# A change to a kernel

A Trainium2 kernel in Tile. Each change is traced through the code before it is run; then its result is given, and at the end why.

## The inputs

From the reference program:

~~~python
D_MODEL = 1024
BATCH = 1
SEQ = 512
DEPTH = 1
D_MIX = 2 * D_MODEL
D_ML = D_MIX // 2
N_ML_HEADS = 4
ML_HEAD_DIM = D_ML // N_ML_HEADS
QK_CONV = 4
ML_CHUNK = 128
D_CV = D_MIX - D_ML
CV_KERNEL = 31
N_IN = 2 * D_ML + D_ML + D_ML + 2 * N_ML_HEADS + 2 * D_CV
D_FF = ((8 * D_MODEL // 3 + 127) // 128) * 128
FFN_KERNEL = 3
N_MOD = 6
EPS = 1e-6
DEPTH_2 = 2
CHUNK = 64
Q_BLOCK = 128
N_MIXERS = 2
FOX_HEADS = 16
FOX_HEAD_DIM = D_MODEL // FOX_HEADS
HGRN_EXPAND = 128
HGRN_HEADS = D_MODEL // HGRN_EXPAND
HGRN_HEAD_DIM = HGRN_EXPAND
D_FF_2 = -(-8 * D_MODEL // (3 * 256)) * 256
N_FOX = (DEPTH_2 + 1) // 2
N_HGRN = DEPTH_2 // 2
_drawn_inputs = setup_inputs
def setup_inputs(seed=0):
    out = dict(first_inputs(seed))
    for name, value in second_inputs(seed + 1).items():
        if name != "x":
            out[name + "_2"] = value
    return out
def setup_inputs(seed=0):
    import zlib
    import numpy as np
    out = dict(_drawn_inputs(seed))
    spreads = {}
    factors = {'qk_conv_b': 8.0,
     'igate_b': 200.0,
     'cv_ln_b': 4.023,
     'ffn_conv_b': 3.252,
     'hgrn_gnorm_2': 133.042}
    for name, (base, spread) in spreads.items():
        noise = np.random.default_rng([zlib.crc32(name.encode()), seed]).standard_normal(out[name].shape)
        drawn = base * np.exp(spread * noise) if base else spread * noise
        out[name] = __import__('jax').numpy.asarray(drawn.astype(out[name].dtype))
    for name, factor in factors.items():
        out[name] = (out[name] * factor).astype(out[name].dtype)
    return out
~~~

## The kernel

This version passes the check below. Parts that the changes do not touch are left out, as marked.

~~~python
from contextlib import contextmanager
import numpy as np
import concourse.bass as bass
import concourse.tile as tile
from concourse import mybir
from concourse.masks import make_identity
F32 = mybir.dt.float32
F32R = mybir.dt.float32r
U8 = mybir.dt.uint8
AF = mybir.ActivationFunctionType
ALU = mybir.AluOpType
PSUM = bass.MemoryType.PSUM
T = 512
HALVES = (slice(0, 256), slice(256, 512))
# ... lines 15 to 20 left out
FOXH = 16
# ... lines 22 to 28 left out
PCOL = {}
# ... lines 30 to 45 left out
        blk = w[:, start + g * 256:start + (g + 1) * 256].reshape(2, 4, 128, 256)
# ... lines 47 to 50 left out
def layout(inp):
    g = {k: np.asarray(v) for k, v in inp.items()}
    out = {}
    out["xT"] = np.ascontiguousarray(g["x"][0].reshape(T, KB, 128).transpose(2, 1, 0)).reshape(128, KB * T)
# ... lines 55 to 84 left out
    def ffn(tag, up, down, first, second):
        out["up" + tag] = units(up, [s for j in range(FFB) for s in (first + 128 * j, second + 128 * j)])
        for i, (c0, n) in enumerate(CHUNKS):
            out["dn%s%d" % (tag, i)] = units(down[c0 * 128:(c0 + n) * 128], seq(0, 8))
    ffn("a", g["ffn_up"][0], g["ffn_down"][0], FFB * 128, 0)
    for i, tag in enumerate("bc"):
        ffn(tag, g["ffn_w_in_2"][i], g["ffn_w_out_2"][i], 0, FFB * 128)
    w = g["fox_w_in_2"][0]
    out["wff"] = np.ascontiguousarray(w[:, 3072:].reshape(KB, 128, FOXH).transpose(1, 0, 2)).reshape(128, 8 * FOXH)
# ... lines 94 to 102 left out
class Weights:
# ... lines 104 to 109 left out
    def load(self, upto):
        k = self.k
        while len(self.raw) < min(upto, len(self.src)):
            n, u = self.src[len(self.raw)]
            ap = k.A[n]
            t = k.wp.tile([128, 1024], F32, name="w", tag="w", bufs=k.bufs["w"])[:, 0:ap.shape[2]]
            k.nc.sync.dma_start(t, ap[u])
            self.raw.append(t)
    def split(self, upto):
        k, nc = self.k, self.k.nc
        while self.done < min(upto, len(self.src)):
# ... lines 121 to 123 left out
            wh = k.wp.tile([128, 1024], F32R, name="wh", tag="wh", bufs=k.bufs["wh"])[:, 0:size]
            nc.scalar.copy(wh, raw)
            wl = k.wp.tile([128, 1024], F32R, name="wl", tag="wl", bufs=k.bufs["wl"])[:, 0:size]
            k.V.tensor_sub(wl, raw, wh.bitcast(F32))
            self.ready.append((wh, wl))
# ... lines 129 to 140 left out
    def take(self, n=128, ahead=2, load=True):
# ... lines 142 to 146 left out
        wh, wl = self.ready.pop(0)
        return v(wh), v(wl)
class Blocks:
    def __init__(self, tiles):
        self.tiles = tiles
    def __getitem__(self, at):
        return self.tiles[at[1] // 4][:, at[1] % 4 * 128:at[1] % 4 * 128 + 128]
class Out:
    def __init__(self, k):
        self.k, self.y, self.last = k, [None] * KB, {}
        self.ss = k.blk("ss")
    def square(self, m, hf):
        k = self.k
        c = slice(0, T) if hf is None else HALVES[hf]
        k.square_acc(self.ss[:, c], self.y[m][:, c], m == 0)
    def r(self, hf):
        return self.k.rms(self.ss[:, HALVES[hf]], D)
class Norm:
    def __init__(self, k, g, gn, name=None):
        self.k, self.g, self.gn, self.name = k, g, gn, name
        self.U, self.rb, self.n, self.done = [], {}, [0, 0], set()
        self.ss, self.last, self.box = None, {}, {"r": {}}
    def chain(self, out, hf):
# ... lines 170 to 174 left out
        self.rb[hf] = k.bcast(r)
# ... lines 176 to 184 left out
    def block(self, j, hf):
        k, nc, c = self.k, self.k.nc, HALVES[hf]
        x, s = k.X[j][:, c], self.gn[:, j:j + 1]
        k.residual(x, self.out.y[j][:, c], self.rb[hf], self.g[:, j:j + 1])
        if len(self.U) <= j:
            self.U.append((k.blk("U", F32R), k.blk("U", F32R)))
        hi, lo = self.U[j][0][:, c], self.U[j][1][:, c]
        nc.scalar.activation(hi, x, AF.Copy, scale=s)
        k.V.scalar_tensor_tensor(lo, x, s, hi.bitcast(F32), op0=ALU.mult, op1=ALU.subtract)
        if self.ss is None:
            self.ss = k.blk("ss")
        k.square_acc(self.ss[:, c], x, j == 0)
    def pre(self, hf):
        k, c = self.k, HALVES[hf]
        yield
        r = self.box["r"][hf] = k.rms(self.ss[:, c], D)
        yield
        if "rb" not in self.box:
            self.box["rb"] = k.blk("rb")
        k.nc.scalar.copy(self.box["rb"][:, c], k.bcast(r))
        self.done.add(hf)
    def get(self, kb, hf):
        k = self.k
        while hf not in self.rb:
# ... lines 209 to 211 left out
    def finish(self):
        while len(self.done) < 2:
            self.k.slot()
        if self.name:
            self.k.dump(self.name, self.k.X)
class ModNorm:
    box = None
    def __init__(self, k, g, gain, shift):
        self.k, self.g, self.gain, self.shift = k, g, gain, shift
        self.U, self.rb, self.n, self.ss = [], {}, [0, 0], None
    def chain(self, out, hf):
# ... lines 223 to 226 left out
        rb = k.bcast(r)
        if self.ss is None:
            self.ss = k.blk("ss")
        for j in range(KB):
            x = k.X[j][:, c]
            k.residual(x, out.y[j][:, c], rb, self.g[:, j:j + 1])
            if j == KB - 1:
                last = k.tmp(shape=[128, 256])
                k.nc.scalar.activation(last, x, AF.Square)
            else:
                k.square_acc(self.ss[:, c], x, j == 0)
            yield
        for _ in range(3):
            yield
        r = k.rms(self.ss[:, c], D, [last])
        yield
        rb = k.tmp(shape=[128, 256])
        k.nc.scalar.copy(rb, k.bcast(r))
        self.rb[hf] = rb
    def get(self, kb, hf):
        k, c = self.k, HALVES[hf]
        while hf not in self.rb:
            k.slot()
        while self.n[hf] < min(kb + 2, KB):
            j = self.n[hf]
            t = k.tmp(shape=[128, 256])
            k.V.tensor_mul(t, k.X[j][:, c], self.rb[hf])
            if len(self.U) <= j:
                self.U.append((k.blk("U", F32R), k.blk("U", F32R)))
            hi, lo = self.U[j][0][:, c], self.U[j][1][:, c]
            for o in (hi, t):
                k.nc.scalar.activation(o, t, AF.Identity, scale=self.gain[:, j:j + 1], bias=self.shift[:, j:j + 1])
            k.V.tensor_sub(lo, t, hi.bitcast(F32))
            self.n[hf] += 1
        return self.U[kb]
    def finish(self):
        self.k.dump("x1", self.k.X)
class Final:
    def __init__(self, k, g):
        self.k, self.g = k, g
    def chain(self, out, hf):
# ... lines 268 to 271 left out
        rb = k.bcast(r)
        o = k.out.rearrange("p (k t) -> p k t", k=KB)
        for j in range(KB):
            x = k.X[j][:, c]
            k.residual(x, out.y[j][:, c], rb, self.g[:, j:j + 1])
# ... lines 277 to 279 left out
class Kernel:
# ... lines 281 to 283 left out
        self.V, self.PE = self.nc.vector, self.nc.tensor
        self.load_ahead = 5
        self.posts, self.sides = [], []
        self.waiting = []
# ... lines 288 to 291 left out
    def blk(self, tag, dt=F32, shape=None):
        return self.bp.tile(shape or [128, T], dt, name=tag, tag=tag, bufs=self.bufs[tag])
    def tmp(self, dt=F32, shape=None):
        return self.blk("t", dt, shape)
    def mm(self, shape=None):
        return self.pp.tile(shape or [128, T], F32, name="mm", tag="mm", bufs=4)
    def ax(self, shape=None):
        return self.pp.tile(shape or [128, T], F32, name="ax", tag="ax", bufs=4)
    def small(self, shape, dt=F32, tag="sm", bufs=6):
        return self.sp.tile(shape, dt, name=tag, tag=tag, bufs=bufs)
    def const(self, shape, name, dt=F32):
        return self.cp.tile(shape, dt, name=name, tag=name)
    def p(self, name, i=0, n=1):
        o, _ = PCOL[name]
# ... lines 306 to 323 left out
    def fill(self, gen, late=1000000):
        p = self.tc.cur_priority
        self.tc.cur_priority = p + late
        for _ in gen:
# ... lines 328 to 339 left out
    def mm3(self, ps, lhs, rhs, start, stop):
        (lh, ll), (rh, rl) = lhs, rhs
        mm = self.PE.matmul
        mm(ps, lh, rh, start=start, stop=False)
        mm(ps, lh, rl, start=False, stop=False)
        mm(ps, ll, rh, start=False, stop=stop)
    def unit(self, U, evac, lag=1):
        wh, wl = self.W.take()
        ps = self.mm()
        kb = wh.shape[1]
        for k in range(kb):
            self.mm3(ps, (wh[:, k], wl[:, k]), U[k], k == 0, k == kb - 1)
# ... lines 352 to 355 left out
    def unit_tok(self, U, evac, lag=1, ax=0):
        ws = [self.W.take(256), self.W.take(256)]
        mm = self.PE.matmul
        for tb in range(4):
            ts = slice(tb * 128, (tb + 1) * 128)
            ps = (self.ax if tb < ax else self.mm)([128, 256])
            for k in range(KB):
                wh, wl = ws[k // 4]
                lh, ll = U[k][0][:, ts], U[k][1][:, ts]
                mm(ps, lh, wh[:, k % 4], start=k == 0, stop=False)
                mm(ps, lh, wl[:, k % 4], start=False, stop=False)
                mm(ps, ll, wh[:, k % 4], start=False, stop=k == 7)
# ... lines 368 to 371 left out
    def group(self, n, get, evacs, kb=KB, ahead=1):
        ws = [self.W.take(ahead=n - 1 + ahead if i == 0 else 0, load=i == 0) for i in range(n)]
        pss = [self.mm() for _ in range(n)]
        for k in range(kb):
            U = get(k)
            for (wh, wl), ps in zip(ws, pss):
                self.mm3(ps, (wh[:, k], wl[:, k]), U, k == 0, k == kb - 1)
            if k == kb - 1:
                for ps, ev in zip(pss, evacs):
                    self.post(lambda ps=ps, ev=ev: ev(ps), 0)
            self.slot()
    def group_halves(self, norm, evacs, extra=None, tag="Q"):
        n = len(evacs)
        ws = [self.W.take(ahead=(5 if n == 4 else 3) if i == 0 else 0, load=i == 0) for i in range(4)]
        ws += [self.W.take_blocks(tag) for _ in range(4, n)]
        pss = [self.mm() if i < 4 else self.ax() for i in range(n)]
        for hf, c in enumerate(HALVES):
# ... lines 389 to 393 left out
            for e, (k, i) in enumerate(sorted(((k, i) for k in range(KB) for i in range(n)), key=key)):
                U = norm.get(k, hf)
# ... lines 396 to 403 left out
        for ps, ev in zip(pss, evacs):
            self.post(lambda ps=ps, ev=ev: ev(ps), 0)
        self.slot()
    def tail(self, F, out, evac, nxt, done=4):
        kb, n = len(F), KB - done
        ws = [self.W.take(ahead=n - 1 if i == 0 else 0, load=i == 0) for i in range(n)]
        pss = [self.mm() for _ in range(n)]
        for hf, c in enumerate(HALVES):
            for i, ((wh, wl), ps) in enumerate(zip(ws, pss)):
                for k in range(kb):
                    self.mm3(ps[:, c], (wh[:, k], wl[:, k]), (F[k][0][:, c], F[k][1][:, c]), k == 0, k == kb - 1)
# ... lines 415 to 419 left out
    def tail_all(self, get, out, evac, nxt):
        ws = [self.W.take(ahead=3 if i == 0 else 0, load=i == 0) for i in range(4)]
        F = []
        for hf, c in enumerate(HALVES):
            pss = {}
            def run(i, k):
                (wh, wl), U = ws[i], F[k]
                self.mm3(pss[i][:, c], (wh[:, k], wl[:, k]), (U[0][:, c], U[1][:, c]), k == 0, k == KB - 1)
# ... lines 428 to 430 left out
            if hf == 0:
                for i in range(4):
                    pss[i] = self.mm()
# ... lines 434 to 441 left out
            for i in todo:
                if hf == 0:
                    ws.append(self.W.take_blocks("H"))
                pss[i] = self.mm()
# ... lines 446 to 452 left out
    def col_sums(self, ps, ss, more=()):
        src, n = [ss, *more], ps.shape[1]
        for i, a in enumerate(src):
# ... lines 456 to 462 left out
    def bcast(self, r):
        n = r.shape[1]
        ps = self.ax([128, n * 128])
        for tb in range(n):
            self.PE.transpose(ps[:, tb * 128:(tb + 1) * 128], r[:, tb:tb + 1].to_broadcast([128, 128]), self.ident)
        return ps
    def rms(self, ss, n, more=()):
        tbs = ss.shape[1] // 128
        ps = self.ax([128, tbs, 128])
        self.col_sums(ps, ss, more)
        v = self.small([128, tbs], tag="v")
        self.V.tensor_scalar(v, ps[:, :, 0], 1.0 / n, EPS, op0=ALU.mult, op1=ALU.add)
        return self.rpow(v)
    def square_acc(self, ss, src, first):
        nc = self.nc
        if first:
            nc.scalar.activation(ss, src, AF.Square)
        else:
            sq = self.tmp(shape=list(src.shape))
            nc.scalar.activation(sq, src, AF.Square)
            self.V.tensor_add(ss, ss, sq)
    def hilo(self, src, tag, tag2=None):
        nc = self.nc
        hi, lo = self.blk(tag, F32R), self.blk(tag2 or tag, F32R)
        nc.scalar.copy(hi, src)
        self.V.tensor_sub(lo, src, hi.bitcast(F32))
        return hi, lo
    def setup(self):
        nc = self.nc
        self.par = self.const([128, NP_], "par")
        nc.sync.dma_start(self.par, self.A["par"])
        self.ident = self.const([128, 128], "ident")
        make_identity(nc, self.ident)
        self.identr = self.const([128, 128], "identr", F32R)
        self.V.tensor_copy(self.identr, self.ident)
        self.ones = self.const([128, 128], "ones")
        self.V.memset(self.ones, 1.0)
        self.sel4 = self.const([128, 1], "sel4")
# ... lines 501 to 503 left out
        self.neghalf = self.const([128, 16], "neghalf")
        self.V.memset(self.neghalf, -0.5)
    def load_x(self):
        X = []
        src = self.A["xT"].rearrange("p (k t) -> p k t", k=KB)
        for k in range(KB):
            t = self.blk("X")
            self.nc.sync.dma_start(t, src[:, k])
            X.append(t)
        return X
    def rows_hilo(self, src, tag):
        n = src.shape[0]
        hi, lo = self.blk(tag, F32R, [n, T]), self.blk(tag, F32R, [n, T])
        self.nc.scalar.copy(hi, src)
        self.V.tensor_sub(lo, src, hi.bitcast(F32))
        return hi, lo
    def row_bcast(self, rows, h):
        hi, lo = rows
        n = hi.shape[0]
        ps = self.ax()
        sel = self.identr[0:n, h:h + 1].to_broadcast([n, 128])
        self.PE.matmul(ps, sel, hi, start=True, stop=False)
        self.PE.matmul(ps, sel, lo, start=False, stop=True)
        return ps
    def ada_load(self, j):
        raw = [self.blk("H") for _ in range(4)]
# ... lines 530 to 532 left out
    def gemv(self, get, n):
        ps = self.ax([128, n])
        for k in range(KB):
            o = k % 4 * 32
            self.PE.matmul(ps[o:o + 32], self.cs[:, k:k + 1].to_broadcast([128, 32]), get(k), start=k < 4, stop=k >= 4)
        s = self.tmp(shape=[128, n])
        self.nc.scalar.copy(s, ps)
        return s
    def to_cols(self, s):
        n = s.shape[1] // 128
        ps = self.ax([128, n, 128])
        for i in range(n):
            self.PE.matmul(ps[:, i], s[:, i * 128:(i + 1) * 128], self.sel4.to_broadcast([128, 128]), start=i == 0, stop=i == n - 1)
# ... lines 546 to 567 left out
    def start(self):
        nc = self.nc
        wg = self.blk("wg", shape=[128, 64])
        nc.sync.dma_start(wg, self.A["wgate"])
        X = self.load_x()
# ... lines 573 to 576 left out
        half_c = self.const([128, 8], "half_c")
        self.V.tensor_scalar(half_c, self.p("c", 0, 8), 0.5, None, op0=ALU.mult)
        th = self.const([128, 8], "thc")
        nc.scalar.activation(th, half_c, AF.Tanh)
        self.cs = self.const([128, 8], "cs")
        self.V.scalar_tensor_tensor(self.cs, th, 1.0, half_c, op0=ALU.add, op1=ALU.mult)
# ... lines 583 to 585 left out
        wgh, wgl = self.blk("wgs", F32R, [128, 8, 8]), self.blk("wgs", F32R, [128, 8, 8])
        wgv = wg.rearrange("p (k n) -> p k n", n=8)
        nc.scalar.copy(wgh, wgv)
        self.V.tensor_sub(wgl, wgv, wgh.bitcast(F32))
        rows, ms, U = {}, {}, []
        def sums(j):
            if j < KB:
                rows[j] = self.gemv(lambda k: raws[j][k // 2][:, k % 2 * 256:k % 2 * 256 + 256], 256)
        def gain(j):
            ps = self.to_cols(rows.pop(j))
# ... lines 596 to 600 left out
        def mod(j):
            m, gp = ms[j]
            t, hi = self.tmp(), self.blk("U", F32R)
            nc.scalar.activation(hi, X[j], AF.Identity, scale=gp, bias=m[:, 0:1])
            nc.scalar.activation(t, X[j], AF.Identity, scale=gp, bias=m[:, 0:1])
            ms[j] = t, hi
        def low(j):
            t, hi = ms.pop(j)
            lo = self.blk("U", F32R)
            self.V.tensor_sub(lo, t, hi.bitcast(F32))
            U.append((hi, lo))
        def norm(j):
            if j < KB:
                self.V.tensor_mul(X[j], X[j], rb)
        ss = [self.blk("ss"), self.blk("ss"), self.tmp()]
        for k in range(KB):
            self.square_acc(ss[(k + 1) // 4], X[k], k in (0, 3, 7))
        r = self.rms(ss[0], D, ss[1:])
        rb = self.tmp()
        sums(0)
        nc.scalar.copy(rb, self.bcast(r))
# ... lines 622 to 630 left out
        gates = self.ax([8, T])
        pss = [self.mm() for _ in range(4)] + [self.ax() for _ in range(2)]
        done = [0] * 6
        for s in range(KB):
# ... lines 635 to 641 left out
            elif 1 < s < 5:
                ws.append(self.W.take_blocks("G" if s == 2 else "Y"))
# ... lines 644 to 647 left out
            def run(part):
                for i, k in part:
                    wh, wl = ws[i]
                    self.mm3(pss[i], (wh[:, k], wl[:, k]), U[k], k == 0, k == KB - 1)
# ... lines 652 to 662 left out
            half = len(todo) // 2
            run(todo[:half])
            nextu(2)
            sums(s + 2)
            run(todo[half:])
            nextu(3)
        return U, gates, pss
    def first(self):
# ... lines 671 to 673 left out
        G, Y = [], []
        cvw = self.p("cv_dw_w", 0, 248)
        th_ = {}
        def ev_gt(j):
            def f(ps):
                th_[j] = self.tmp()
                nc.scalar.activation(th_[j], ps, AF.Tanh, scale=0.5)
            return f
        def conv(j):
            y = self.blk("Y")
            nc.scalar.activation(y, G[j], AF.Identity, scale=cvw[:, 240 + j:241 + j], bias=self.p("cv_dw_b", j))
            yield
            for s in range(1, CVK):
                w = (30 - s) * 8 + j
                self.V.scalar_tensor_tensor(y[:, s:], G[j][:, :T - s], cvw[:, w:w + 1], y[:, s:],
                                            op0=ALU.mult, op1=ALU.add)
                yield
            Y.append(y)
            if j == 1:
                ysum.append(self.blk("ss"))
                self.V.tensor_add(ysum[0], Y[0], Y[1])
# ... lines 695 to 697 left out
        mod = self.const([128, 32], "mod")
        fins = []
        def ev_a(j):
            def f(ps):
                g = self.blk("G")
                self.V.scalar_tensor_tensor(g, th_.pop(j), 1.0, ps, op0=ALU.add, op1=ALU.mult)
                G.append(g)
                self.fill(conv(j))
            return f
        for ps, ev in zip(pss, [ev_gt(0), ev_a(0), ev_gt(1), ev_a(1), ev_gt(2), ev_a(2)]):
# ... lines 708 to 710 left out
        for j in range(3, 8):
            self.unit(U, ev_gt(j))
            self.unit(U, ev_a(j))
            if j in (4, 6):
                fins.append(self.ada_part(mod, j // 2 - 2, "H", "H"))
        V = [[self.blk("X") for _ in range(2)] for _ in range(4)]
        H = [None] * 8
        qk, tho = {}, {}
        def ev_qk(h, i):
            def f(ps):
                blk = (i // 2) * 8 + h * 2 + i % 2
                w = lambda j: self.p("qk_conv_w", j * 16 + blk)
                t = self.tmp()
                nc.scalar.activation(t, ps, AF.Identity, scale=w(3), bias=self.p("qk_conv_b", blk))
                for s in range(1, 4):
                    self.V.scalar_tensor_tensor(t[:, s:], ps[:, :T - s], w(3 - s), t[:, s:], op0=ALU.mult, op1=ALU.add)
                q = self.blk("Q")
# ... lines 728 to 730 left out
        def ev_o(i):
            def f(ps):
                tho[i] = self.blk("Q")
                nc.scalar.activation(tho[i], ps, AF.Tanh, scale=0.5)
            return f
        def ev_v(h):
            def f(tb, ps):
                nc.scalar.copy(V[tb][h // 2][:, (h % 2) * 256:(h % 2) * 256 + 256], ps)
            return f
        for h in range(NH):
# ... lines 741 to 745 left out
            self.side(self.ml_head(h, qk, V, tho, H))
# ... lines 747 to 749 left out
        X = self.X = self.load_x()
        def ev_h(n):
            def f(ps):
                mix.y[n] = self.blk("Q")
                nc.scalar.copy(mix.y[n], ps)
            return f
        def getH(k):
            while H[k] is None:
                self.slot()
            return H[k]
        yhl = []
        self.side(self.y_chain(Y, ysum[0], yhl))
# ... lines 762 to 771 left out
        gm = self.const([128, 8], "gm")
        gp2 = self.const([128, 8], "gp2")
        self.gm2 = self.const([128, 8], "gm2")
        nxt = ModNorm(self, gm, gp2, sh2)
        def ev_y(n, ps, hf):
            c = slice(0, T) if hf is None else HALVES[hf]
# ... lines 778 to 785 left out
        def modulation():
            for _ in range(5):
# ... lines 788 to 790 left out
            for _ in range(9):
# ... lines 792 to 800 left out
        def ada_g2(j):
            if j in (5, 7):
                fins.append(self.ada_part(mod, 4 + j // 2, "G", "Q"))
# ... lines 804 to 812 left out
    def gate_chain(self, ps):
        nc = self.nc
        g8 = self.blk("Q", shape=[8, T])
        self.V.tensor_scalar(g8, ps, self.p("gate_b")[0:8], None, op0=ALU.add)
        F = self.blk("Q", shape=[8, T])
# ... lines 818 to 820 left out
        selI = self.ident[0:8, 0:4]
        selF = self.const([8, 4], "selF")
        self.V.tensor_scalar(selF, self.ident[0:8, 4:8], -1.0, None, op0=ALU.mult)
        yield
        psA = self.ax([4, T])
        self.PE.matmul(psA, selI, g8, start=True, stop=False)
        self.PE.matmul(psA, selF, F, start=False, stop=True)
        psF = self.ax([4, T])
        self.PE.matmul(psF, self.ident[0:8, 4:8], F, start=True, stop=True)
        yield
        Ar = self.blk("Q", shape=[4, T])
        self.V.tensor_copy(Ar, psA)
        M = self.blk("Q", shape=[4, T])
        self.V.tensor_tensor_scan(M, Ar, Ar, 0.0, op0=ALU.max, op1=ALU.max)
        mt = self.blk("Q", shape=[4, T])
        self.V.tensor_add(mt, M, psF)
        negM = self.tmp(shape=[4, T])
        self.V.tensor_scalar(negM, M, -1.0, None, op0=ALU.mult)
        self.negM = self.rows_hilo(negM, "rb")
# ... lines 840 to 842 left out
        for tb in range(4):
            ts = slice(tb * 128, (tb + 1) * 128)
            self.PE.matmul(pc[:, 0, tb], Ar[:, ts], self.ident[0:4, 0:4], start=True, stop=True)
            self.PE.matmul(pc[:, 1, tb], mt[:, ts], self.ident[0:4, 0:4], start=True, stop=True)
        yield
        self.acol = self.const([128, 4, 4], "acol")
        self.V.tensor_copy(self.acol, pc[:, 0])
        self.em2 = self.const([128, 4, 4], "em2")
        nc.scalar.activation(self.em2, pc[:, 1], AF.Exp, scale=-2.0)
        self.dump("gates", [Ar, mt])
    def ml_head(self, h, qk, V, tho, H):
# ... lines 854 to 861 left out
        for sb in range(4):
            n = T - sb * 128
            e = self.tmp()
            nc.scalar.activation(e[:, :n], nb[:, sb * 128:], AF.Exp, bias=self.acol[:, sb, h:h + 1])
            nc.gpsimd.affine_select(out=e[:, 0:128], in_=e[:, 0:128], pattern=[[1, 128]],
                                    compare_op=ALU.is_ge, fill=0.0, base=0, channel_multiplier=-1)
            E.append(e)
        def scores(sb):
            n = T - sb * 128
# ... lines 871 to 875 left out
        def mul(sb, s):
            n = T - sb * 128
# ... lines 878 to 888 left out
        ds = self.tmp()
# ... lines 890 to 895 left out
        ssq = self.tmp()
        for e in range(2):
            ps = self.ax()
            c0 = (h % 2) * 256 + e * 128
            for sb in range(4):
                self.PE.matmul(ps[:, sb * 128:], V[sb][h // 2][:, c0:c0 + 128], E[sb][:, :T - sb * 128],
                               start=sb == 0, stop=sb == 3)
            num.append(ps)
            if e:
                yield
                sq = self.tmp()
# ... lines 907 to 918 left out
        self.V.tensor_scalar(d2, d2, EPS, None, op0=ALU.mult)
# ... lines 920 to 924 left out
        rb = self.bcast(r)
        yield
        rbs = self.tmp()
        nc.scalar.copy(rbs, rb)
        hn = []
        for e in range(2):
            t = self.tmp()
# ... lines 932 to 935 left out
        for e in range(2):
# ... lines 937 to 940 left out
            H[hb] = self.hilo(t, "H")
    def y_chain(self, Y, ys, out):
        nc = self.nc
        for _ in range(3):
# ... lines 945 to 947 left out
        vs = self.blk("ss")
        for j in range(8):
            yield
            self.V.scalar_tensor_tensor(Y[j], mu, -1.0 / D, Y[j], op0=ALU.mult, op1=ALU.add)
            if j < 7:
                self.square_acc(vs, Y[j], j == 0)
            else:
                sq = self.tmp()
                nc.scalar.activation(sq, Y[j], AF.Square)
# ... lines 957 to 959 left out
        rb = self.blk("rb")
        nc.scalar.copy(rb, self.bcast(r))
        for j in range(8):
            yield
            t = self.tmp()
            self.V.scalar_tensor_tensor(t, Y[j], self.p("cv_ln_g", j), rb, op0=ALU.mult, op1=ALU.mult)
            nc.scalar.activation(t, t, AF.Silu, bias=self.p("cv_ln_b", j))
            self.dump("y%d" % j, [t])
            out.append(self.hilo(t, "G", "Y"))
    def cum_logsig(self, out, x, n):
        nc = self.nc
        a = self.tmp(shape=[n, T])
# ... lines 972 to 976 left out
        b = self.tmp(shape=[n, T])
        self.V.scalar_tensor_tensor(b, x, 0.0, a, op0=ALU.min, op1=ALU.subtract)
        for tb in range(4):
            ts = slice(tb * 128, (tb + 1) * 128)
# ... lines 981 to 983 left out
    def residual(self, x, y, rb, g):
        t = self.tmp(shape=list(x.shape))
        self.V.tensor_mul(t, y, rb)
        self.V.scalar_tensor_tensor(x, t, g, x, op0=ALU.mult, op1=ALU.add)
    def ffn(self, norm, nxt, beside=lambda j: None):
# ... lines 989 to 993 left out
        def ev_g(j):
            def f(ps):
                s_[j] = s = self.tmp()
                if box is None:
                    t = self.ffn_conv(ps, FFB + j)
                else:
                    t = self.tmp()
                    self.V.tensor_mul(t, ps, box["rb"])
                nc.scalar.activation(s, t, AF.Silu)
                if box is not None:
                    self.V.tensor_mul(s, s, box["rb"])
            return f
        def ev_u(j, F):
            def f(ps):
# ... lines 1008 to 1010 left out
                F.append(self.hilo(s, "H"))
            return f
        def ev_d(ci, m, ps, hf=None):
            c = slice(0, T) if hf is None else HALVES[hf]
            if ci == 0:
                acc[m] = self.blk("Y")
                nc.scalar.copy(acc[m], ps)
# ... lines 1018 to 1021 left out
        for ci, (c0, n) in enumerate(CHUNKS):
            F = []
            js = list(range(c0, c0 + n))
            if ci == 0:
                m = 3
                self.group_halves(norm, [e for j in range(m) for e in (ev_g(j), ev_u(j, F))], tag="H" if box is None else "G")
# ... lines 1028 to 1035 left out
                return F[k]
            ev = lambda m: lambda ps, ci=ci: ev_d(ci, m, ps)
            self.group(2, getF, [ev(0), ev(1)], kb=n)
            last = ci == len(CHUNKS) - 1
            for m in range(2, 4 if last else 8):
                self.unit(F, ev(m))
            if last:
                self.tail(F, out, lambda m, ps, hf: ev_d(ci, m, ps, hf), nxt)
    def ffn_conv(self, ps, b):
        nc = self.nc
        t = self.tmp()
        w = lambda i: self.p("ffn_conv_w", i * 44 + b)
        nc.scalar.activation(t, ps, AF.Identity, scale=w(2), bias=self.p("ffn_conv_b", b))
        for s in (1, 2):
            self.V.scalar_tensor_tensor(t[:, s:], ps[:, :T - s], w(2 - s), t[:, s:], op0=ALU.mult, op1=ALU.add)
        return t
    def gains(self, layer, i):
        return self.p("norm_gains", (layer * 4 + i) * 8, 8)
    def proj_out(self, O, nxt):
        out = Out(self)
        def ev(m, ps, hf=None):
            c = slice(0, T) if hf is None else HALVES[hf]
            if out.y[m] is None:
                out.y[m] = self.blk("Y")
            self.nc.scalar.copy(out.y[m][:, c], ps[:, c])
            out.square(m, hf)
        def get(k):
            while O[k] is None:
                self.slot()
            return O[k]
        self.rate = 1.5
        self.group(3, get, [lambda ps, m=m: ev(m, ps) for m in range(3)])
        self.unit(O, lambda ps: ev(3, ps))
        self.drain()
        self.rate = 1.0
        self.tail(O, out, ev, nxt)
    def fox(self, norm, nxt):
        nc = self.nc
        U, box = norm.U, norm.box
        wfh, wfl = self.wf
        V = [[self.blk("G") for _ in range(2)] for _ in range(4)]
        qs, ks, O = {}, {}, [None] * 8
        fl = self.ax([FOXH, T])
        def extra(k, u, c):
            self.mm3(fl[:, c], (wfh[:, k], wfl[:, k]), u, k == 0, k == 7)
        half = lambda b: slice(b * 64, (b + 1) * 64)
        def ev_q(p):
# ... lines 1083 to 1102 stand in the diff
            def f(tb, ps):
                nc.scalar.activation(V[tb][g // 2][:, (g % 2) * 256:(g % 2) * 256 + 256], ps, AF.Copy,
                                     scale=box["r"][tb // 2][:, tb % 2:tb % 2 + 1])
            return f
        gate = self.fox_gate(fl, box)
        def first(ps):
            for _ in range(3):
                next(gate)
            ev_q(0)(ps)
        self.group_halves(norm, [first, ev_k(0), ev_q(1), ev_k(1)], extra=extra)
        self.maxside, self.rate = 2, 1.0
        self.side(gate)
        for p in range(8):
            if p % 2 == 0:
                self.unit_tok(U, ev_v(p // 2), ax=2 if p == 0 else 0)
            if p >= 2:
                self.unit(U, ev_q(p))
                self.unit(U, ev_k(p))
            self.side(self.fox_pair(p, qs, ks, V, O))
        self.proj_out(O, nxt)
    def fox_gate(self, ps, box):
        nc = self.nc
# ... lines 1125 to 1140 stand in the diff
        mm = self.PE.matmul
        while p not in ks or getattr(self, "C", None) is None:
# ... lines 1143 to 1150 stand in the diff
        sums = self.small([128, 2, 4], tag="sums")
        def logits(*tbs):
            L = [self.ax() for _ in range(2)]
            o, out = 0, []
            for tb in tbs:
                n = tb * 128
                out.append([L[b][:, o:o + n + 128] for b in range(2)])
                o += n + 128
            for tb, o in zip(tbs, out):
                for b in range(2):
# ... lines 1161 to 1176 stand in the diff
        L3 = logits(3)
        yield
        soft(3, L3[0])
        L2 = logits(2)
        yield
        soft(2, L2[0])
        L1 = logits(1, 0)
        yield
        soft(1, L1[0])
        soft(0, L1[1])
        rs = self.small([128, 2, 4], tag="rs")
        self.V.reciprocal(rs, sums)
        for tb in (3, 2, 0, 1):
            for b in range(2):
                self.V.tensor_scalar(pr[b][tb], pr[b][tb], rs[:, b, tb:tb + 1], None, op0=ALU.mult)
        yield
        yield
        def trans(bank, b, *tbs):
            o = 0
            for tb in tbs:
                for sb in range(tb + 1):
                    self.PE.transpose(bank[:, o:o + 128], pr[b][tb][:, sb * 128:(sb + 1) * 128], self.ident)
                    o += 128
            return bank
        T3 = [trans(self.ax(), b, 3) for b in range(2)]
        yield
        nc.scalar.copy(e3[0], T3[0])
        self.V.tensor_copy(e3[1], T3[1])
        T2 = [trans(self.ax(), b, 2, 0) for b in range(2)]
        yield
        nc.scalar.copy(e2[0], T2[0])
        self.V.tensor_copy(e2[1], T2[1])
        T1 = self.ax([128, 2, 256])
        for b in range(2):
            trans(T1[:, b], b, 1)
        yield
        nc.scalar.copy(e1, T1)
        yield
        po = self.ax()
        blocks = [(tb, sb) for tb in (3, 2, 0, 1) for sb in range(tb + 1)]
        for tb, sb in blocks:
            for b in range(2):
                h = 2 * p + b
                mm(po[b * 64:(b + 1) * 64, tb * 128:(tb + 1) * 128],
                   V[sb][h // 8][:, (h % 8) * 64:(h % 8 + 1) * 64], pr[b][tb][:, sb * 128:(sb + 1) * 128],
                   start=(tb, sb) == blocks[0], stop=(tb, sb) == blocks[-1])
        yield
        if self.dump_fn:
            t = self.tmp()
            nc.scalar.copy(t, po)
            self.dump("foxo%d" % p, [t])
        O[p] = self.hilo(po, "H")
    def lower_bound(self):
        nc = self.nc
        t = self.p("lb", 0, 24)
        row = lambda a, i: a[:, i * 8:(i + 1) * 8]
        mx = self.const([128, 8], "lbm")
        self.V.tensor_max(mx, row(t, 0), row(t, 1))
        self.V.tensor_max(mx, mx, row(t, 2))
        e = self.const([128, 24], "lbe")
        for i in range(3):
            self.V.tensor_sub(row(e, i), row(t, i), mx)
        nc.scalar.activation(e, e, AF.Exp)
        a = self.const([128, 8], "lba")
        self.V.tensor_add(a, row(e, 0), row(e, 1))
        s = self.const([128, 8], "lbs")
        self.V.tensor_add(s, a, row(e, 2))
        self.V.reciprocal(s, s)
        self.lb = self.const([128, 8], "lbv")
        self.V.tensor_mul(self.lb, a, s)
        self.oml = self.const([128, 8], "oml")
        self.V.tensor_scalar(self.oml, self.lb, -1.0, 1.0, op0=ALU.mult, op1=ALU.add)
    def level_masks(self):
        nc = self.nc
        m = self.const([128, 7, 64], "lmask", U8)
        for i, B in enumerate((64, 32, 16, 8, 4, 2, 1)):
            f = self.tmp(shape=[128, 64])
            nc.gpsimd.memset(f, 1.0)
            nn = 64 // B
            if nn > 1:
                v, pat = f.rearrange("p (n b) -> p n b", b=B), lambda s: [[s, nn], [0, B]]
            else:
                v, pat = f, lambda s: [[0, B]]
            nc.gpsimd.affine_select(out=v, in_=v, pattern=pat(-2 * B), compare_op=ALU.is_ge, fill=0.0,
                                    base=0, channel_multiplier=1)
            nc.gpsimd.affine_select(out=v, in_=v, pattern=pat(2 * B), compare_op=ALU.is_ge, fill=0.0,
                                    base=B - 1, channel_multiplier=-1)
            self.V.tensor_copy(m[:, i], f)
        self.lmask = m
    def fox_setup(self):
        nc = self.nc
        n = 8 * FOXH
        wf = self.blk("G", shape=[128, n])
        nc.sync.dma_start(wf, self.A["wff"])
        wfh, wfl = self.const([128, 8, FOXH], "wfh", F32R), self.const([128, 8, FOXH], "wfl", F32R)
        wfv = wf.rearrange("p (k n) -> p k n", n=FOXH)
# ... lines 1273 to 1288 stand in the diff
        Fs, qs, gs, O = {}, {}, {}, [None] * 8
        V = [[None] * 2 for _ in range(4)]
        def ev_f(h):
            def f(ps):
                t = self.tmp()
                self.V.tensor_mul(t, ps, box["rb"])
                nc.scalar.activation(t, t, AF.Sigmoid)
                f = self.blk("G")
                self.V.tensor_scalar(f, t, self.oml[:, h:h + 1], self.lb[:, h:h + 1], op0=ALU.mult, op1=ALU.add)
                Fs[h] = f
            return f
        def ev_q(h):
            def f(ps):
                q = self.blk("Q")
                self.V.tensor_mul(q, ps, box["rb"])
                qs[h] = q
            return f
        def ev_g(h):
            def f(ps):
                g = self.blk("Q")
                self.V.tensor_mul(g, ps, box["rb"])
                nc.scalar.activation(g, g, AF.Silu)
                gs[h] = g
            return f
        def ev_v(g):
            def f(tb, ps):
                if V[tb][g // 2] is None:
                    V[tb][g // 2] = self.blk("Y")
                nc.scalar.activation(V[tb][g // 2][:, (g % 2) * 256:(g % 2) * 256 + 256], ps, AF.Copy,
                                     scale=box["r"][tb // 2][:, tb % 2:tb % 2 + 1])
            return f
        self.group_halves(norm, [ev_f(h) for h in range(6)])
        for h in range(6, 8):
            self.unit(U, ev_f(h))
        self.maxside, self.rate = 3, 1.1
        for h in range(6):
            self.side(self.hgrn_head(h, Fs, qs, gs, V, O))
            self.unit(U, ev_q(h))
            self.unit(U, ev_g(h))
            if h % 2 == 0:
                self.unit_tok(U, ev_v(h // 2))
        for h in (6, 7):
            self.side(self.hgrn_head(h, Fs, qs, gs, V, O))
            self.unit(U, ev_q(h))
        self.unit_tok(U, ev_v(3))
        for h in (6, 7):
            self.unit(U, ev_g(h))
        self.proj_out(O, nxt)
    def hgrn_head(self, h, Fs, qs, gs, V, O):
# ... lines 1338 to 1340 left out
        kk, bl = Fs[h], self.blk("Q")
# ... lines 1342 to 1344 left out
        for tb in range(4):
            ts = slice(tb * 128, (tb + 1) * 128)
            self.V.tensor_tensor_scan(bl[:, ts], self.ones, bl[:, ts], 0.0, op0=ALU.mult, op1=ALU.add)
        while h not in qs:
            yield
        q = qs[h]
        mm = self.PE.matmul
        pd = self.ax()
        for i in range(4):
            ts = slice(i * 128, (i + 1) * 128)
            mm(pd[:, ts], kk[:, ts], q[:, ts], start=True, stop=True)
        Pd = self.tmp()
        i4 = lambda a: a.rearrange("p (i n) -> p i n", n=128)
        def factors(B):
            v = lambda a: a.rearrange("p (n two b) -> p n two b", two=2, b=B)
            nn = T // (2 * B)
            bm = v(bl)[:, :, 0, B - 1:B].to_broadcast([128, nn, B])
            W = self.tmp()
# ... lines 1363 to 1370 left out
        def prod(W):
            ps = self.ax()
            for i in range(4):
                ts = slice(i * 128, (i + 1) * 128)
                mm(ps[:, ts], W[:, ts], W[:, ts], start=True, stop=True)
            return ps
        def put(li, B, ps):
            half = lambda a: a.rearrange("p (i n two b) -> p i n two b", i=4, two=2, b=B)[:, :, :, 1]
            self.V.copy_predicated(half(Pd), self.lmask[:, li].rearrange("p (n b) -> p n b", b=B)[:, None]
                                           .to_broadcast([128, 4, 64 // B, B]), half(ps))
        Bs = (64, 32, 16, 8, 4, 2, 1)
        W = factors(Bs[0])
        yield
        self.V.tensor_tensor(i4(Pd), i4(pd), self.ident[:, None, :].to_broadcast([128, 4, 128]), op=ALU.mult)
        ps = None
        for li, B in enumerate(Bs):
# ... lines 1387 to 1392 left out
            W = Wn
# ... lines 1394 to 1396 left out
        EL, ER = self.tmp(), self.tmp()
# ... lines 1398 to 1401 left out
        nc.scalar.activation(et[:, 0:1], tot(1), AF.Exp)
        nc.scalar.activation(et[:, 1:2], tot(2), AF.Exp)
        put(6, 1, ps)
        yield
        self.V.tensor_mul(EL[:, 0:384], EL[:, 0:384], kk[:, 0:384])
        self.V.tensor_mul(ER[:, 0:384], ER[:, 0:384], q[:, 128:])
        self.V.tensor_scalar(tile_(EL, 3), tile_(EL, 0), et[:, 0:1], None, op0=ALU.mult)
        self.V.tensor_scalar(tile_(ER, 3), tile_(ER, 2), et[:, 1:2], None, op0=ALU.mult)
        yield
        po1 = self.ax([128, 2, 128])
        mm(po1[:, 0], tile_(EL, 0), tile_(ER, 0), start=True, stop=True)
        mm(po1[:, 1], tile_(EL, 2), tile_(ER, 2), start=True, stop=True)
        po2 = self.ax([128, 2, 256])
        for i, l in enumerate((3, 1)):
            for j, r in enumerate((1, 3)):
                mm(po2[:, i, j * 128:(j + 1) * 128], tile_(EL, l), tile_(ER, r), start=True, stop=True)
        yield
        P1 = EL[:, 0:256].rearrange("p (i n) -> p i n", i=2)
        nc.scalar.copy(P1, po1)
        P2 = ER.rearrange("p (i n) -> p i n", i=2)
        nc.scalar.copy(P2, po2)
        yield
        while V[3][h // 4] is None or h not in gs:
            yield
        po = self.ax()
        vs = lambda s: V[s][h // 4][:, (h % 4) * 128:(h % 4 + 1) * 128]
        for i in range(4):
            mm(tile_(po, i), vs(i), tile_(Pd, i), start=i == 0, stop=False)
        mm(tile_(po, 1), vs(0), P1[:, 0], start=False, stop=False)
        mm(tile_(po, 3), vs(2), P1[:, 1], start=False, stop=False)
        mm(po[:, 256:], vs(0), P2[:, 0], start=False, stop=False)
        mm(po[:, 256:], vs(1), P2[:, 1], start=False, stop=True)
        yield
        sq = self.tmp()
        nc.scalar.activation(sq, po, AF.Square)
        yield
        r = self.rms(sq, 128)
        yield
        rbo = self.bcast(r)
        yield
        rbs = self.tmp()
        nc.scalar.copy(rbs, rbo)
        o = self.tmp()
        self.V.scalar_tensor_tensor(o, po, self.p("gnorm"), rbs, op0=ALU.mult, op1=ALU.mult)
        self.V.tensor_mul(o, o, gs[h])
        self.dump("hgo%d" % h, [o])
# ... lines 1448 to 1454 stand in the diff
        for h in range(NH):
            names += some("wqk", 4 * h, 4 * h + 4) + some("wv", 2 * h, 2 * h + 2) + some("wo", 2 * h, 2 * h + 2)
        names += every("woh") + every("woy")
        def ffn(tag):
            out = []
            for i, (c0, n) in enumerate(CHUNKS):
                out += some("up" + tag, 2 * c0, 2 * (c0 + n)) + every("dn%s%d" % (tag, i))
            return out
        names += ffn("a") + some("wfqk", 0, 4)
        for p in range(8):
            if p % 2 == 0:
                names += some("wfv", p, p + 2)
            if p >= 2:
                names += some("wfqk", 2 * p, 2 * p + 2)
        names += every("wfo") + ffn("b") + every("whf")
        for h in range(6):
            names += some("whqg", 2 * h, 2 * h + 2)
            if h % 2 == 0:
                names += some("whv", h, h + 2)
        names += some("whqg", 12, 13) + some("whqg", 14, 15) + some("whv", 6, 8) + some("whqg", 13, 14) + some("whqg", 15, 16)
        names += every("who") + ffn("c")
        with tc.tile_pool(name="cp", bufs=1) as self.cp, tc.tile_pool(name="sp", bufs=8) as self.sp, \
                tc.tile_pool(name="bp", bufs=1) as self.bp, tc.tile_pool(name="wp", bufs=1) as self.wp, \
                tc.tile_pool(name="pp", bufs=1, space=PSUM) as self.pp, tc.manual_schedule(engines={mybir.EngineType.PE, mybir.EngineType.SP}):
            self.W = Weights(self, names)
            self.setup()
            norm, beside = self.first()
            nxt = Norm(self, self.gm2, self.gains(0, 0), "x2")
            self.ffn(norm, nxt, beside)
            if self.stop == 1:
                return
            norm, nxt = nxt, Norm(self, self.gains(0, 1), self.gains(0, 2), "xmid0")
            self.fox(norm, nxt)
            if self.stop == 2:
                return
            norm, nxt = nxt, Norm(self, self.gains(0, 3), self.gains(1, 0), "xend0")
            self.ffn(norm, nxt)
            if self.stop == 3:
                return
            norm, nxt = nxt, Norm(self, self.gains(1, 1), self.gains(1, 2), "xmid1")
            self.hgrn(norm, nxt)
            if self.stop == 4:
                return
            norm, nxt = nxt, Final(self, self.gains(1, 3))
            self.ffn(norm, nxt)
            self.drain()
def kernel(**inputs):
# ... lines 1502 to 1508 stand in the diff
        Kernel(tc, A, out).run()
    r = run_bass_kernel_spmd(nc, [{"in_" + n: a for n, a in arrays.items()}], core_ids=[0])
    y = np.asarray(r.results[0]["out_0_dram"]).reshape(128, KB, T)
    return np.ascontiguousarray(y.transpose(2, 1, 0)).reshape(1, T, D)
~~~

## The check

Each version is built for the chip and then run in the instruction-level simulator with its race detector on. The run must end, and the outputs must be finite and agree with the reference within bounds. A version can fail by a data race, a semaphore race, a deadlock, NaN or inf, wrong values, a read of memory that it has not written, or a refusal by the build. The simulator fills memory that was never written with NaN and refuses most reads of bytes that still belong to an earlier tile. Tile gives a tile its slot at its first write; tiles of one tag take their slots in the order in which the code first writes them, while other ready work may be reordered; a deadlock over slots is found when the kernel is built.

## Change 1, to the kernel above

~~~diff
--- before.py
+++ after.py
@@ -1083,20 +1083,23 @@
             def f(ps):
                 v = self.blk("Q")
                 self.V.scalar_tensor_tensor(v, ps, -0.125, box["rb"], op0=ALU.mult, op1=ALU.mult)
-                qs[p] = [self.blk("Y", F32R) for _ in range(2)]
-                for b, q in enumerate(qs[p]):
+                qs[p] = [self.blk("Y", F32R) for _ in range(2)], [self.blk("Z", F32R) for _ in range(2)]
+                for b, (q, q2) in enumerate(zip(*qs[p])):
+                    nc.gpsimd.memset(q2[half(1 - b)].bitcast(F32), 1.0)
                     nc.scalar.copy(q[half(b)], v[half(b)])
                     self.V.tensor_sub(q[half(1 - b)], v[half(b)], q[half(b)].bitcast(F32))
+                    nc.scalar.copy(q2[half(b)], q[half(b)].bitcast(F32))
             return f
         def ev_k(p):
             def f(ps):
                 v = self.blk("Q")
                 self.V.tensor_mul(v, ps, box["rb"])
-                hi, lo = [self.blk("Y", F32R) for _ in range(2)], self.blk("Q", F32R)
-                for b, k in enumerate(hi):
+                hi, lo = [self.blk("Y", F32R) for _ in range(2)], [self.blk("Z", F32R) for _ in range(2)]
+                for b, (k, k2) in enumerate(zip(hi, lo)):
+                    nc.gpsimd.memset(k2[half(1 - b)].bitcast(F32), 0.0)
                     nc.scalar.copy(k[half(b)], v[half(b)])
                     nc.scalar.copy(k[half(1 - b)], v[half(b)])
-                    self.V.tensor_sub(lo[half(b)], v[half(b)], k[half(b)].bitcast(F32))
+                    self.V.tensor_sub(k2[half(b)], v[half(b)], k[half(b)].bitcast(F32))
                 ks[p] = hi, lo
             return f
         def ev_v(g):
@@ -1125,16 +1128,13 @@
         fl = self.tmp(shape=[FOXH, T])
         self.V.tensor_mul(fl, ps, box["rb"][0:FOXH])
         self.V.tensor_scalar(fl, fl, self.p("fox_b")[0:FOXH], None, op0=ALU.add)
-        Z = self.tmp(shape=[64, T])
-        self.V.memset(Z, 0.0)
-        C = Z[0:FOXH]
+        C = self.tmp(shape=[FOXH, T])
         yield
         yield from self.cum_logsig(C, fl, FOXH)
         yield
-        rows = self.blk("Q", F32R)
-        for o in (0, 64):
-            nc.scalar.copy(rows[o:o + 64], Z)
-            self.V.tensor_sub(rows[o + 32:o + 32 + FOXH], C, rows[0:FOXH].bitcast(F32))
+        rows = self.blk("rb", F32R, [64, T])
+        nc.scalar.copy(rows[0:FOXH], C)
+        self.V.tensor_sub(rows[32:32 + FOXH], C, rows[0:FOXH].bitcast(F32))
         self.C = rows
     def fox_pair(self, p, qs, ks, V, O):
         nc = self.nc
@@ -1143,8 +1143,12 @@
             yield
         for _ in range(4 if p == 0 else 2):
             yield
-        q, (k, kl) = qs[p], ks[p]
-        sel = [self.selc[b * 64:b * 64 + 64, 2 * p + b:2 * p + b + 1].to_broadcast([64, 128]) for b in range(2)]
+        (q, q2), (k, k2) = qs[p], ks[p]
+        for b in range(2):
+            for o in (0, 32):
+                h = 2 * p + b
+                r = (1 - b) * 64 + o
+                nc.gpsimd.dma_start(k2[b][r:r + 1].bitcast(F32), self.C[o + h:o + h + 1].bitcast(F32))
         e1 = self.blk("Q", shape=[128, 2, 256])
         e3, e2 = [self.tmp(), self.tmp()], [self.tmp(), self.tmp()]
         pr = [[e2[b][:, 384:], e1[:, b], e2[b][:, 0:384], e3[b]] for b in range(2)]
@@ -1161,16 +1165,13 @@
                     mm(o[b], q[b][:, tb * 128:tb * 128 + 128], k[b][:, :tb * 128 + 128], start=tb == tbs[0], stop=False)
             for tb, o in zip(tbs, out):
                 for b in range(2):
-                    hs = slice(b * 64, (b + 1) * 64)
-                    mm(o[b], q[b][hs, tb * 128:tb * 128 + 128], kl[hs, :tb * 128 + 128], start=False, stop=False)
-                    mm(o[b], sel[b], self.C[hs, :tb * 128 + 128], start=False, stop=False)
-            for tb, o in zip(tbs, out):
-                for b in range(2):
-                    mm(o[b][:, tb * 128:], self.identr, self.maskr, start=False, stop=tb == tbs[-1])
+                    mm(o[b], q2[b][:, tb * 128:tb * 128 + 128], k2[b][:, :tb * 128 + 128], start=False, stop=tb == tbs[-1])
             return out
         def soft(tb, L):
             for b in range(2):
                 e = pr[b][tb]
+                diag = L[b][:, tb * 128:]
+                self.V.tensor_add(diag, diag, self.maskb)
                 mn = self.small([128, 1], tag="mn")
                 self.V.tensor_reduce(out=mn, in_=L[b], axis=mybir.AxisListType.X, op=ALU.min)
                 nc.scalar.activation(e, L[b], AF.Exp, scale=-1.0, bias=mn, accum_out=sums[:, b, tb:tb + 1])
@@ -1273,16 +1274,10 @@
         nc.scalar.copy(wfh, wfv)
         self.V.tensor_sub(wfl, wfv, wfh.bitcast(F32))
         self.wf = wfh, wfl
-        maskb = self.tmp(shape=[128, 128])
-        nc.gpsimd.memset(maskb, 0.0)
-        nc.gpsimd.affine_select(out=maskb, in_=maskb, pattern=[[-1, 128]], compare_op=ALU.is_ge,
+        self.maskb = self.const([128, 128], "maskb")
+        nc.gpsimd.memset(self.maskb, 0.0)
+        nc.gpsimd.affine_select(out=self.maskb, in_=self.maskb, pattern=[[-1, 128]], compare_op=ALU.is_ge,
                                 fill=1.0e30, base=0, channel_multiplier=1)
-        self.selc = self.const([128, FOXH], "selc", F32R)
-        for o in (0, 64):
-            rows = self.ident[o:o + 64]
-            self.V.tensor_add(self.selc[o:o + 64], rows[:, o:o + FOXH], rows[:, o + 32:o + 32 + FOXH])
-        self.maskr = self.const([128, 128], "maskr", F32R)
-        nc.scalar.copy(self.maskr, maskb)
     def hgrn(self, norm, nxt):
         nc = self.nc
         U, box = norm.U, norm.box
@@ -1448,7 +1443,7 @@
         O[h] = self.hilo(o, "H")
     def run(self):
         tc, nc = self.tc, self.nc
-        self.bufs = {"w": 3, "wh": 4, "wl": 4, "X": 8, "U": 16, "Y": 8, "G": 8, "Q": 8, "H": 16, "t": 8, "rb": 2, "ss": 3, "wg": 1, "wgs": 2}
+        self.bufs = {"w": 3, "wh": 4, "wl": 4, "X": 8, "U": 16, "Y": 8, "G": 8, "Q": 8, "Z": 8, "H": 16, "t": 8, "rb": 2, "ss": 3, "wg": 1, "wgs": 2}
         every = lambda n: [(n, range(self.A[n].shape[0]))]
         some = lambda n, a, b: [(n, range(a, b))]
         names = every("wglu")
@@ -1502,7 +1497,7 @@
     import concourse.bacc as bacc
     from concourse.bass_utils import run_bass_kernel_spmd
     arrays = layout(inputs)
-    nc = bacc.Bacc("TRN2", target_bir_lowering=False, num_devices=1)
+    nc = bacc.Bacc("TRN2", target_bir_lowering=False, num_devices=1, dynamic_dma_scratch_size=256)
     A = {n: nc.dram_tensor("in_" + n, a.shape, F32, kind="ExternalInput").ap() for n, a in arrays.items()}
     out = nc.dram_tensor("out_0_dram", (128, KB * T), F32, kind="ExternalOutput").ap()
     with tile.TileContext(nc) as tc:
~~~

### Trace

1. The hunks, in order.
 - `ev_q`: adds two "Z" tiles q2 per pair. Each has a GpSimd memset of 1.0 on one half and a ScalarE copy of q's high half on the other.
 - `ev_k`: `lo` moves from one "Q" tile to two "Z" tiles k2, with a zero memset on one half and a `tensor_sub` on the other.
 - `fox_gate`: `C` becomes a "t" tile [16, 512]. `rows` moves from "Q" [128, 512] to "rb" [64, 512], with 32 partitions written.
 - `fox_pair`: `sel` goes; four GpSimd DMAs copy rows of `self.C` into k2.
 - `logits`: three kinds of matmul become one K=128 matmul.
 - `soft`: VectorE adds `maskb` into PSUM.
 - `fox_setup`: `selc` and `maskr` go; `maskb` becomes a constant.
 - `run`: "Z": 8. `kernel`: `dynamic_dma_scratch_size=256`.

2. Algebra, b=0, p=0. q[0] holds q_hi on 0-63 and q_lo on 64-127, and k[0] holds k_hi on both, so the first matmul gives q_hi·k_hi + q_lo·k_hi. q2[0] holds q_hi on 0-63 and 1.0 on 64-127. k2[0] holds k_lo on 0-63, and on 64-127 zeros except rows 64 and 96. The second matmul gives q_hi·k_lo + 1.0·(C_hi + C_lo). The old path gave the same sum: `selc` had ones at rows h and 32+h. For b=1, p=7: h=15, r=(1-1)*64+o, so 0 and 32; sources are rows 15 and 47. Both were written (0:16 and 32:48). The signs and head index agree with the removed code.

3. Is every byte of Z written before the matmul? q2: `memset(q2[half(1 - b)]...)` and `copy(q2[half(b)], ...)` cover 128 partitions. k2: memset on half(1-b), `tensor_sub` on half(b). The DMA rows lie inside the memset half, a write after a write that Tile tracks by tile access. The DMA is traced before `logits(3)`, so the matmul waits for it. `rows` partitions 16-31 and 48-63 stay unwritten, but only rows o+h with h ≤ 15 are read. No unwritten byte is met.

4. Is `self.C` there when the DMA is traced? `while p not in ks or getattr(self, "C", None) is None:` holds the generator, and `self.C = rows` follows the two writes. Each DMA waits on the writer of its row by Tile's dependencies.

5. "rb" has two slots. First writes run: negM hi and lo, the `y_chain` rb, norm x2's rb, C's rows, then the next norm's rb. C's rows can take the slot of negM or `y_chain`, whose readers ended in the mixer. The x2 rb stays live through `ev_k(7)`. The third claimant is `pre` of the next norm, in the `group_halves` that follows the output projection. By then the evacuations of all q and k are traced and depend on nothing later. No cycle.

6. "Z" has 8 slots at 4 per pair: pairs 0 and 1 fill all. Pair 2's first memset needs a "Z" slot free, after a pair's `logits(1, 0)`. "Y" already has the same rhythm: q and k take 4 of 8 per pair and end at the same logits. Could GpSimd block itself, memset of pair 2 ahead of DMA of pair 0? DMA 0 needs only C and its own memset. The memset of pair 2 cannot get its slot before a release that follows DMA 0, so the scheduler cannot place it first. "Q" loses `lo` and `rows`, which only eases it. "t" keeps its count in `fox_gate`.

7. PSUM. In `logits(1, 0)` tb=1 spans columns 0:256 and tb=0 spans 256:384. `start=tb == tbs[0]` clears the bank's bits once; tb=0's first matmul then overwrites, as the Trainium skill's page on PSUM states for clear bits. Both first-type matmuls come before both second-type ones, so accumulation is whole. `stop` falls on the last matmul of the bank, in tb=0. `soft` runs after, and no later matmul adds to that bank, so the VectorE write meeting the bits does not matter.

8. `tensor_add(diag, diag, self.maskb)`: one PSUM input, one SBUF input, fp32 output into PSUM; the same skill page allows one tensor input from PSUM and 4-byte writes. diag is the last 128 columns: 128:256 for tb=1, 0:128 for tb=0, 384:512 for tb=3. The mask is 1e30 where column exceeds row; `ALU.min` and `scale=-1.0` send those entries to 0. `tensor_reduce` and the Exp read after the add by Tile's tracking, and two engines in one bank are serialized.

9. Engine legality. The GpSimd memsets of the "Z" tiles touch SBUF only, on partitions 0-63 or 64-127. The `tensor_sub` into rows[32:48] has both inputs starting at partition 0, so the two-quadrant hazard does not arise. The DMAs have F32 on both sides, so there is no cast, and rows are one partition of 2 KiB, 512 elements each side. The F32R operands take values written through F32 views: 1.0, 0.0 and already rounded C rows, so no value is lost. Whether a build check wants each writer of an F32R operand to be declared F32R is not stated; the Trainium skill does not say. This stays a residual risk.

10. Space. Z adds 8*2048 = 16384 bytes per partition. `selc` (64) goes, and `maskr` (512) is replaced by `maskb` (512). Net growth is 16320. The scratch shrinks from 16384 to 256, freeing 16128. The net need is 192 bytes beyond the former total. The listed bp and wp tags before the change add to 198.75 KiB: 44 for weights, 16+32+16+16+16+32+16 for X, U, Y, G, Q, H, t, 10 for rb and ss, 0.75 for wg and wgs. The printed constants are a few KiB, but `NP_` is left out, so the exact slack cannot be formed. A miss needs slack below 192 bytes.

11. Does a 256-byte scratch hold the SWDGE descriptors? At 16 bytes a descriptor, that is 16 per partition line. One row copy of 2 KiB needs few descriptors: at most one data and one completion descriptor per engine and side. Four DMAs per pair are small. The overflow that the hang page warns of needs many descriptors in one ring; this pattern does not show that.

12. Weighing. Values, lifetimes, slots and PSUM use close. The riskiest new access is the DMA into k2 rows over the memset; it closes by the DMA being traced before `L3 = logits(3)` and after `self.C = rows`. What remains is the build: the F32 views into F32R operands, the narrow scratch and 192 bytes of space. None is shown to fail, so the forecast is a pass with some doubt toward a refusal.

Verdict before the run: it passes the check (chance of passing: 66 in 100).

### Result

The version passed the check.

## Why change 1 passed

A near version deadlocked:

~~~text
DeadlockException: Deadlock detected!
Tile Z_7711 (needed by I-7716, InstMemset from kernel.py::1099) is waiting for a slot of tag 'Z' (without tag= or offset=, a tile's tag is its name) of pool 'bp' (bufs=7); all of that tag's slots are held by Z_7668, Z_7669, Z_7682, Z_7683, Z_7696, Z_7697, Z_7710.
Tile wh_8124 (needed by I-8125, InstTensorCopy from kernel.py::125) is waiting for a slot of tag 'wh' (without tag= or offset=, a tile's tag is its name) of pool 'wp' (bufs=4); all of that tag's slots are held by wh_7722, wh_7732, wh_7850, wh_7856.
If the tiles on a line above must be live at the same time, raise bufs= for their tag or give some of them another tag.
[cut]
~~~

From that version to this one:

~~~diff
--- before.py
+++ after.py
@@ -1149,5 +1149,5 @@
                 h = 2 * p + b
                 r = (1 - b) * 64 + o
-                nc.sync.dma_start(k2[b][r:r + 1].bitcast(F32), self.C[o + h:o + h + 1].bitcast(F32))
+                nc.gpsimd.dma_start(k2[b][r:r + 1].bitcast(F32), self.C[o + h:o + h + 1].bitcast(F32))
         e1 = self.blk("Q", shape=[128, 2, 256])
         e3, e2 = [self.tmp(), self.tmp()], [self.tmp(), self.tmp()]
@@ -1444,5 +1444,5 @@
     def run(self):
         tc, nc = self.tc, self.nc
-        self.bufs = {"w": 3, "wh": 4, "wl": 4, "X": 8, "U": 16, "Y": 8, "G": 8, "Q": 8, "Z": 7, "H": 16, "t": 8, "rb": 2, "ss": 3, "wg": 1, "wgs": 2}
+        self.bufs = {"w": 3, "wh": 4, "wl": 4, "X": 8, "U": 16, "Y": 8, "G": 8, "Q": 8, "Z": 8, "H": 16, "t": 8, "rb": 2, "ss": 3, "wg": 1, "wgs": 2}
         every = lambda n: [(n, range(self.A[n].shape[0]))]
         some = lambda n, a, b: [(n, range(a, b))]
@@ -1498,5 +1498,5 @@
     from concourse.bass_utils import run_bass_kernel_spmd
     arrays = layout(inputs)
-    nc = bacc.Bacc("TRN2", target_bir_lowering=False, num_devices=1, dynamic_dma_scratch_size=1024)
+    nc = bacc.Bacc("TRN2", target_bir_lowering=False, num_devices=1, dynamic_dma_scratch_size=256)
     A = {n: nc.dram_tensor("in_" + n, a.shape, F32, kind="ExternalInput").ap() for n, a in arrays.items()}
     out = nc.dram_tensor("out_0_dram", (128, KB * T), F32, kind="ExternalOutput").ap()
~~~

The likeliest breaking point was the new "Z" tag. Each pair writes two Z tiles in `ev_q` and two in `ev_k`, and one list evacuates pairs 0 and 1: `[first, ev_k(0), ev_q(1), ev_k(1)]`. That is eight tiles, and a pair's tiles are read until its last matmul `mm(o[b], q2[b]..., k2[b]...)` in `logits(1, 0)`. The line that holds is `"Z": 8`.

The near version had 7. By the message, seven tiles held every slot, and `Z_7711`, needed by an `InstMemset`, waited. The numbering fits pairs 0 and 1 entire but for the last k2 of `ev_k(1)`, whose memset is the waiter.

The rule, from the message: tiles of one tag that must be live together need that many `bufs`. The message does not name what kept pair 0 from releasing. Likely it is the fixed order from `manual_schedule` on PE and SP: PE work of pair 1 stands before pair 0's last logits. `wh_8124`, also waiting, agrees with a stalled PE.

The near version also issued the row copies from `nc.sync`, whose queue is in that fixed order too, so a copy waiting for `Z_7711`'s memset could hold back later weight loads. 8 slots with `nc.sync`, and 7 with `nc.gpsimd`, are not run. The near version gave no program; the pass settles nothing about the chip.

The trace in hindsight. Step 6 decided it: it counted 4 Z tiles per pair and "pairs 0 and 1 fill all". It then tested only pair 2 against pair 0, and did not ask whether pairs 0 and 1 must be live together, which is where 7 slots failed. The sums recount: 198.75 KiB of listed tags, 16384 - 64 = 16320, and 16320 - 16128 = 192 bytes.

Step 10 took the former scratch as 16384 bytes per partition from a skill page and lacked `NP_`. Step 11's descriptor count was a guess. The result settles for the checker the doubts of steps 9 to 11: the F32 views into F32R operands, the space and the 256-byte scratch. It does not show the scratch is enough on a chip.

To carry over. When a change adds a tile tag in an evacuation that handles two pairs at once under a fixed PE and SP order, count the tiles both pairs write before the first pair's last read, and compare that with `bufs`.
